# A change to a kernel

A Trainium2 kernel in raw Bass. Each change is traced through the code before it is run; then its result is given, and at the end why.

## The inputs

From the reference program:

~~~python
D_MODEL = 1024
BATCH = 1
SEQ = 1024
DEPTH = 1
MIX_WIDTH = D_MODEL
ATTN_HEAD_DIM = 64
ATTN_WIDTH = MIX_WIDTH // 2
ATTN_HEADS = ATTN_WIDTH // ATTN_HEAD_DIM
ATTN_KV_HEADS = ATTN_HEADS // 4
ATTN_KV_WIDTH = ATTN_KV_HEADS * ATTN_HEAD_DIM
WINDOW = 128
ATTN_BLOCK = 128
HGRN_KEY_DIM = 128
HGRN_WIDTH = MIX_WIDTH - ATTN_WIDTH
HGRN_HEADS = HGRN_WIDTH // HGRN_KEY_DIM
HGRN_VAL_DIM = HGRN_WIDTH // HGRN_HEADS
HGRN_KEY_WIDTH = HGRN_HEADS * HGRN_KEY_DIM
CHUNK = 64
IN_SPLITS = (ATTN_WIDTH, ATTN_KV_WIDTH, ATTN_KV_WIDTH, HGRN_KEY_WIDTH, HGRN_KEY_WIDTH, HGRN_WIDTH, HGRN_WIDTH)
IN_COLS = sum(IN_SPLITS)
IN_OFFSETS = tuple(int(s) for s in np.cumsum(IN_SPLITS)[:-1])
D_FF = ((8 * D_MODEL) // 3 + 255) // 256 * 256
CONV_WIDTH = 3
N_MOD = 6
EPS = 1e-6
POOL_WIDTH = D_MODEL // 2
POOL_WINDOWS = (2, 4, 8, 16)
N_POOL_GROUPS = len(POOL_WINDOWS)
POOL_GROUP_DIM = POOL_WIDTH // N_POOL_GROUPS
DIFF_HEAD_DIM = 64
N_DIFF_HEADS = D_MODEL // (4 * DIFF_HEAD_DIM)
def setup_inputs(seed=0):
    out = dict(first_inputs(seed))
    for name, value in second_inputs(seed + 1).items():
        if name != "x":
            out[name + "_2"] = value
    return out
def setup_inputs(seed=0):
    import zlib
    import numpy as np
    out = dict(_drawn_inputs(seed))
    spreads = {}
    factors = {'mix_norm_g': 3.098,
     'attn_sinks': 64.0,
     'attn_out_g': 9.968,
     'hgrn_lb_logits': 6.619,
     'hgrn_out_g': 5.482,
     'ffn_norm_g': 3.048,
     'conv_b': 8.0,
     'lam_q1_2': 5.934,
     'lam_k1_2': 5.034,
     'lam_q2_2': 64.0,
     'lam_k2_2': 64.0}
    for name, (base, spread) in spreads.items():
        noise = np.random.default_rng([zlib.crc32(name.encode()), seed]).standard_normal(out[name].shape)
        drawn = base * np.exp(spread * noise) if base else spread * noise
        out[name] = jnp.asarray(drawn.astype(out[name].dtype))
    for name, factor in factors.items():
        out[name] = (out[name] * factor).astype(out[name].dtype)
    return out
~~~

## The kernel

This version passes the check below. Parts that the changes do not touch are left out, as marked.

~~~python
import numpy as np
import concourse.bass as bass
from concourse import mybir
from concourse.alu_op_type import AluOpType as ALU
F32 = mybir.dt.float32
F32R = mybir.dt.float32r
U32 = mybir.dt.uint32
ACT = mybir.ActivationFunctionType
AX = mybir.AxisListType
P = 128
D = 1024
T = 1024
KD = D // P
NB = T // P
# ... lines 15 to 18 left out
EPS = 1e-6
HEADS = 4
DH = 64
WINDOWS = (2, 4, 8, 16)
LEVELS = 7
NEG = -1e30
FAR = 1e32
F_TINY = 2.0 ** -63
SLOPE_STEP = 2.0 ** (-8.0 / HEADS)
LAMBDA_INIT = 0.2
T_F, T_Q, T_I, T_G, T_QA, T_KA, T_VA = 0, 4, 8, 12, 16, 20, 21
IN_TILES = 22
T_LN = 22
ATTN_UNITS = 6
M_SHIFT, M_SCALE, M_GATE, M_SHIFT_F, M_SCALE_F, M_GATE_F = (8 * n for n in range(6))
ADA_CHUNK = 512
# ... lines 35 to 40 stand in the diff
for _name, _width in (("c", 8), ("ada_b", 48), ("mix_g", 8), ("b_in", 22), ("attn_g", 4), ("lb0", 4), ("lb1", 4),
                      ("hgrn_g", 4), ("ffn_g", 8), ("cw0", FT), ("cw1", FT), ("cw2", FT), ("cb", FT), ("final_g", 8),
                      ("pool_scale", 4), ("subln", 1), ("pre_g", 8), ("post_g", 8), ("fpre_g", 8), ("fpost_g", 8)):
    COLS[_name] = (_n, _width)
    _n += _width
NCOLS = _n
C_IDENT, C_AMASK, C_LMASK, C_DIST = 0, 128, 384, 384 + LEVELS * 64
C_CNT = C_DIST + T
NCONST = C_CNT + 4 * 16
U_IN, U_OUT = 0, IN_TILES
U_FFN1 = U_OUT + KD
U_POOL = U_FFN1 + 6 * FG
U_Q = U_POOL + 4
U_BR_A = U_Q + 4
U_KV = U_BR_A + 4
U_GATE = U_KV + 8
# ... lines 57 to 61 left out
def build(nc, wstream, x_t, ada, cols_d, const_d, sinks_d, lams_d, pool_mix, x_spill, out, upto=99):
# ... lines 63 to 80 left out
    eps = small("eps", 1)
# ... lines 82 to 91 left out
    rms = small("rms", 8)
    rinv = small("rinv", 8)
    ms3 = small("ms3", 8)
# ... lines 95 to 122 left out
    ada_first = at("ada_first", [P, ADA_FIRST, KD, ADA_CHUNK], F32, A0)
# ... lines 124 to 133 left out
    def xk(name, shape, dtype, kib):
        return at(name, shape, dtype, XW0 + int(kib * K))
    ada_rest = xk("ada_rest", [P, KD, ADA_CHUNK], F32, 4 * T_G)
    at_p = [xk(f"at_p{j}", [P, T], F32, 88 + 4 * j) for j in range(2)]
    at_pt_s = [xk("at_pt0", [P, T], F32, 96), xw[:, T_VA, :]]
    va_tok = xk("va_tok", [P, NB, P], F32, 100)
    at_qs = xk("at_qs", [P, HALF], F32, 104)
    at_ks = xk("at_ks", [P, 256], F32, 106)
    ada_acc4 = wk("ada_acc4", [P, ADA_FIRST, ADA_CHUNK], F32, 4)
    sq = [wk(f"sq{s}", [P, T], F32, 64 + 4 * s) for s in range(2)]
    sq_sum = wk("sq_sum", [P, T], F32, 0)
    sg = [wk(f"sg{s}", [P, T], F32, 4 + 4 * s) for s in range(2)]
    sg_sum = wk("sg_sum", [P, T], F32, 12)
    y_acc = wk("y_acc", [P, KD, T], F32, 4)
    conv_u = wk("conv_u", [P, T], F32, 32)
    silu_u = wk("silu_u", [P, T], F32, 36)
# ... lines 150 to 160 stand in the diff
    gate_b = xk("gate_b", [P, KD, T], F32, 48)
    df_kv = xk("df_kv", [P, HEADS, 2, T], F32, 52)
    df_e = [xk(f"df_e{c}", [P, T], F32, 84 + 4 * c) for c in range(2)]
    df_at = xk("df_at", [P, NB, P], F32, 92)
    df_k = xk("df_k", [P, T], F32, 96)
    gate_t = [xk(f"gate_t{s}", [P, HALF], F32, 100 + 2 * s) for s in range(2)]
    df_q = xk("df_q", [P, 2, P], F32, 104)
    vt = xk("vt", [P, 4, T], F32, 84)
    do_hi = xk("do_hi", [P, 4, T], F32R, 80)
    do_lo = xk("do_lo", [P, 4, T], F32R, 0)
    y2 = xk("y2", [P, KD, T], F32, 48)
    post_t = [wk(f"post_t{s}", [P, T], F32, 8 + 4 * s) for s in range(2)]
    mix_t = [wk(f"mix_t{s}", [P, T], F32, 64 + 4 * s) for s in range(2)]
    ps = [nc.alloc_psum_tensor(f"ps{s}", [P, T], F32) for s in range(4)]
    ident = const[:, C_IDENT:C_IDENT + P]
    def score_bank(lv):
# ... lines 177 to 183 left out
    def sem(name):
        return nc.alloc_semaphore(name)
# ... lines 186 to 205 left out
    ada_first_ready = [sem(f"ada_first_ready{j}") for j in range(ADA_FIRST)]
    cond_ready, ones_ready, eps_ready = sem("cond_ready"), sem("ones_ready"), sem("eps_ready")
    ada_first_acc, ada_first_sum, mod_first = sem("ada_first_acc"), sem("ada_first_sum"), sem("mod_first")
    ada_rest_ready, ada_rest_acc, ada_rest_sum, mod_rest = (sem("ada_rest_ready"), sem("ada_rest_acc"),
                                                            sem("ada_rest_sum"), sem("mod_rest"))
    sq_ready, sq_added, stat_ready, rms_ready, rinv_ready, rb_ready = (
        sem("sq_ready"), sem("sq_added"), sem("stat_ready"), sem("rms_ready"), sem("rinv_ready"), sem("rb_ready"))
# ... lines 213 to 217 left out
        sem(n) for n in ("hg_k", "hg_b", "hg_d", "hg_qe", "hg_e", "hg_qem", "hg_kem", "hg_p"))
    hg_vs, hg_vt, hg_v, hg_kt, hg_ktok, hg_kv, hg_ss, hg_s, hg_cp, hg_dg, hg_dc, hg_o, hg_sq = (
        sem(n) for n in ("hg_vs", "hg_vt", "hg_v", "hg_kt", "hg_ktok", "hg_kv", "hg_ss", "hg_s", "hg_cp", "hg_dg",
                         "hg_dc", "hg_o", "hg_sq"))
# ... lines 222 to 224 left out
        sem(n) for n in ("at_q", "at_s", "at_m", "at_e", "at_t", "at_pt", "at_o", "at_done"))
    at_sq, at_on, at_ot = sem("at_sq"), sem("at_on"), sem("at_ot")
    mixed_hi, mixed_ready = sem("mixed_hi"), sem("mixed_ready")
    x_back = sem("x_back")
    out_free = sem("out_free")
    ffn = [{n: sem(f"ffn{b}_{n}") for n in ("conv0", "conv", "silu", "act", "hi", "act_ready", "dn_full",
                                            "dn_free")} for b in (1, 2)]
    fin_x, fin_ms, sg_ready, sg_added = sem("fin_x"), sem("fin_ms"), sem("sg_ready"), sem("sg_added")
    spilled = sem("spilled")
    pl_free, pl_w, pl_pooled, pl_mixed, pl_hi, pl_ready = (
        sem(n) for n in ("pl_free", "pl_w", "pl_pooled", "pl_mixed", "pl_hi", "pl_ready"))
    ba_full, ba_free = sem("ba_full"), sem("ba_free")
    gate_full, gate_tanh, gate_used = sem("gate_full"), sem("gate_tanh"), sem("gate_used")
    q_free, kv_free = sem("q_free"), sem("kv_free")
    vd_t, vd_ready, df_qs, df_s, df_m, df_ex, df_a, df_t, df_atr, df_pv, df_oc = (
        sem(n) for n in ("vd_t", "vd_ready", "df_qs", "df_s", "df_m", "df_ex", "df_a", "df_t", "df_atr",
                         "df_pv", "df_oc"))
# ... lines 242 to 249 stand in the diff
    fin_out, stored = sem("fin_out"), sem("stored")
    dve_chain, act_chain, pool_chain = sem("dve_chain"), sem("act_chain"), sem("pool_chain")
    block_cm = nc.Block()
    block = block_cm.__enter__()
    @block.sync
    def _(sp):
        def load_unit(u, s, first=False):
            if not first:
                sp.wait_ge(w_split, 2 * u - 2)
            sp.dma_start(raw[s][:, :], wstream[u, :, :]).then_inc(raw_ready[s], 16)
        def load_ada(j, first=False):
            if not first:
                sp.wait_ge(ada_rest_sum, j)
            sp.dma_start(ada_rest[:, :, :], ada[ADA_FIRST + j, :, :, :]).then_inc(ada_rest_ready, 16)
        sp.dma_start(cols[:, :], cols_d).then_inc(cols_ready, 16)
        for j in range(2):
# ... lines 266 to 273 stand in the diff
                load_unit(2 * i + s, s)
            load_ada(i)
        with sp.Fori(ADA_REST, UPTO.get(upto, UNITS) // 2) as i:
            for s in range(2):
                load_unit(2 * i + s, s)
    @block.gpsimd
    def _(pool):
        pool.memset(ones[:, :], 1.0).then_inc(ones_ready, 1)
        pool.memset(eps[:, :], EPS).then_inc(eps_ready, 1)
        def add_squares(src, total, ready, added, count):
            for k in range(KD):
                pool.wait_ge(ready, count + k + 1)
                if k == 0:
                    pool.tensor_copy(total[:, :], src[0][:, :]).then_inc(added, 1)
                else:
                    pool.wait_ge(added, count + k)
                    pool.tensor_tensor(total[:, :], total[:, :], src[k % 2][:, :], ALU.add).then_inc(added, 1)
        add_squares(sq, sq_sum, sq_ready, sq_added, 0)
        pool.wait_ge(ones_ready, 1)
        def split(u, s, i, first=False):
# ... lines 294 to 319 left out
                pool.tensor_tensor(dst[:, :, 1, :], b4[:, :, 1, :], mid, ALU.subtract).then_inc(hg_d, 1)
        if upto < 3:
            return
        pool.wait_ge(hg_inv, 2)
        for g in range(HEADS):
            o_g = xw[:, T_QA + g, :].rearrange("p (n f) -> p n f", n=NB)
            pool.tensor_tensor(o_g, o_g, at_rinv[:, :].rearrange("p (n a) -> p n a", a=1).broadcast_to([P, NB, P]),
                               ALU.mult).then_inc(at_on, 1)
        def splits(first, end):
            with pool.Fori(first // 2, min(end, UPTO.get(upto, UNITS)) // 2) as i:
                for s in range(2):
                    split(2 * i + s, s, i)
        splits(IN_TILES + 2, U_POOL)
        if upto < 5:
            return
        add_squares(sg, sg_sum, sg_ready, sg_added, 0)
# ... lines 336 to 343 stand in the diff
            for k in range(nk):
                wsl = slice(off + k * P, off + (k + 1) * P)
                a, z = start and k == 0, stop and k == nk - 1
                for h in range(2):
                    sl = slice(h * HALF, (h + 1) * HALF)
                    pe.matmul(ps_out[:, sl], w_hi[s][:, wsl], hi[:, first_k + k, sl], start=a, stop=False)
                    pe.matmul(ps_out[:, sl], w_hi[s][:, wsl], lo[:, first_k + k, sl], start=False, stop=False)
                for h in range(2):
                    sl = slice(h * HALF, (h + 1) * HALF)
                    mm = pe.matmul(ps_out[:, sl], w_lo[s][:, wsl], hi[:, first_k + k, sl], start=False, stop=z)
            return mm
        def gemm_pair(i, u0, hi, lo, free):
            for s in range(2):
                pe.wait_ge(w_split, 2 * (2 * i + (u0 + s)) + 2)
                pe.wait_ge(free, 2 * i + (s + 1))
                unit_tile(ps[s], s, KD, 0, hi, lo).then_inc(unit_done, 1)
# ... lines 360 to 381 left out
        def gemm(units, u0, hi, lo, free, first=0):
            with pe.Fori(first, units // 2) as i:
                gemm_pair(i, u0, hi, lo, free)
        def branch(u0, hi, lo, full, free):
            with pe.Fori(0, 2) as i:
                for s in range(2):
                    pe.wait_ge(w_split, 2 * (2 * i + (u0 + s)) + 2)
                    for n in range(2):
                        pe.wait_ge(free, 4 * i + (2 * s + n + 1))
                        unit_tile(ps[n], s, 4, n * 4 * P, hi, lo).then_inc(unit_done if n else full, 1)
        def token_sums(dst, src):
            for j in range(NB):
                mm = pe.matmul(dst[:, j:j + 1], src[:, j * P:(j + 1) * P], ones[:, :], start=True, stop=True)
            return mm
        def spread(dst, src):
            for j in range(NB):
                mm = pe.matmul(dst[:, j * P:(j + 1) * P], src[:, j:j + 1].broadcast_to([P, P]), ident,
# ... lines 399 to 405 stand in the diff
        def transposes(dst, src, n=NB):
            for j in range(n):
                mm = pe.transpose(dst[:, j * P:(j + 1) * P], src[:, j * P:(j + 1) * P], ident)
            return mm
# ... lines 410 to 417 stand in the diff
        def ada_chunk(j):
            pe.wait_ge(ada_rest_acc, j + 1)
            for n in range(4):
                mm = pe.matmul(ps[3][:, HALF + n:HALF + n + 1], ada_rest[:, 0, n * P:(n + 1) * P], ones[:, :],
                               start=True, stop=True)
            mm.then_inc(ada_rest_sum, 1)
        pe.wait_ge(mod_first, 1)
        first_pair(U_IN, h_hi, h_lo, h_ready, 0)
        ada_chunk(0)
        with pe.Fori(1, ATTN_UNITS // 2) as i:
            gemm_pair(i, U_IN, h_hi, h_lo, in_free)
            ada_chunk(i)
        pe.wait_ge(in_free, 2 + 1)
        transposes(ps[2], xw[:, T_VA, :]).then_inc(va_t, 1)
        def fill(n, f):
            if f % 2 == 0:
# ... lines 434 to 437 left out
        def window(n, first=False, with_ada=False):
# ... lines 439 to 483 left out
        window(0, first=True, with_ada=True)
# ... lines 485 to 489 left out
        if upto < 2:
# ... lines 491 to 536 left out
        if upto < 3:
# ... lines 538 to 551 left out
        gemm(KD, U_OUT, h_hi, h_lo, out_free, first=1)
        norm(1)
        if upto < 5:
            return
        def ffn_phase(f, u0, hready):
# ... lines 557 to 563 left out
                    if n % 4 == 0:
                        pe.wait_ge(w_split, 2 * unit + 2 * s + 2)
                    if n >= 2:
                        pe.wait_ge(f["dn_free"], 8 * i + (n - 9))
                    unit_tile(ps[2 + n % 2], s, 2, (n % 4) * 2 * P, act_hi, act_lo).then_inc(
                        unit_done if n % 4 == 3 else f["dn_full"], 1)
            first_pair(u0, h_hi, h_lo, h_ready, hready)
            for k in range(2):
                up(1, k, u0 + 2 + k)
            with pe.Fori(1, FG) as i:
                pe.wait_ge(f["act"], 2 * i - 1)
                for k in range(2):
                    up(0, k, 6 * i + (u0 + k - 2))
                down(i, 6 * i + u0)
                for k in range(2):
                    pe.wait_ge(f["dn_free"], 8 * i + (k - 1))
# ... lines 580 to 586 stand in the diff
        pe.wait_ge(rinv_ready, 4)
        spread(ps[2], rinv3).then_inc(rb_ready, 1)
        spread(ps[3], rinv).then_inc(rb_ready, 1)
        if upto < 6:
            return
        first_pair(U_POOL, h_hi, h_lo, h_ready, 2 * KD)
        gemm(4, U_POOL, h_hi, h_lo, pl_free, first=1)
        gemm(4, U_Q, h_hi, h_lo, q_free)
        pe.wait_ge(pl_w, 16)
        for g in range(4):
            pe.wait_ge(pl_pooled, g + 1)
            pe.wait_ge(pl_ready, g - 1) if g >= 2 else None
            for h in range(2):
                mm = pe.matmul(half(ps[2 + g % 2], h), pool_w[:, g, :], half(pool_d[:, g, :], h), start=True,
                               stop=True)
            mm.then_inc(pl_mixed, 1)
        pe.wait_ge(pl_ready, 4)
        branch(U_BR_A, br_hi, br_lo, ba_full, ba_free)
        if upto < 7:
# ... lines 606 to 640 left out
                pe.wait_ge(df_atr, NB * h + (i + 1))
                if i:
                    pe.wait_ge(df_oc, NB * h + i)
                for kc in range(i + 1):
                    mm = pe.matmul(ps[3][:, 0:P], df_at[:, kc, :], df_kv[:, h, 1, kc * P:(kc + 1) * P],
                                   start=(kc == 0), stop=(kc == i))
                mm.then_inc(df_pv, 1)
                if i + 1 < NB:
                    gate_half(h, i + 1)
        for h in range(HEADS):
            pe.wait_ge(df_on, h + 1)
            transposes(ps[h], qo[:, h, :]).then_inc(df_ot, 1)
        if upto < 8:
            return
        pe.wait_ge(do_ready, 4)
        branch(U_BR_B, do_hi, do_lo, bb_full, bb_free)
# ... lines 657 to 663 stand in the diff
        norm(6)
    @block.scalar
    def _(act):
        chain = Chain(act, act_chain)
        def root_table():
            act.wait_ge(eps_ready, 1)
            act.activation(warm[:, :], eps[:, :], ACT.Sqrt)
        def squares(n, src, ready, gain=None):
            root_table()
# ... lines 673 to 679 stand in the diff
                        act.wait_ge(sg_added, k - 1)
                    act.activation(sg[k % 2][:, :], src[:, k, :], ACT.Square, scale=gain(k)).then_inc(sg_ready, 1)
        def norm(n, src, ready, gain=None):
            squares(n, src, ready, gain)
            act.wait_ge(stat_ready, n + 1)
            act.activation(rms[:, :], ps[3][:, 0:NB], ACT.Sqrt, bias=eps[:, :], scale=1.0 / D).then_inc(rms_ready, 1)
        def norm_split(m, shift=None):
            for k in range(KD):
                act.wait_ge(nrm_scaled, KD * m + k + 1)
                act.activation(h_hi[:, k, :], sq[k % 2][:, :], ACT.Identity,
                               bias=(mod[:, shift + k:shift + k + 1] if shift is not None else 0.0)).then_inc(nrm_hi, 1)
        act.dma_start(const[:, :], const_d).then_inc(const_ready, 16)
        act.dma_start(sinks[:, :], sinks_d.partition_broadcast(P)).then_inc(sinks_loaded, 16)
        act.dma_start(lams[:, :], lams_d.partition_broadcast(P)).then_inc(lam_loaded, 16)
        act.wait_ge(cols_ready, 16)
        act.activation(cond[:, :], col("c", 0, 8), ACT.Silu).then_inc(cond_ready, 1)
        act.wait_ge(eps_ready, 1)
        norm(0, x, lambda k: act.wait_ge(x_ready[k // 4], 16))
# ... lines 698 to 703 left out
        for s, t in enumerate((T_VA, T_KA)):
            act.wait_ge(unit_done, U_IN + s + 1)
            act.activation(xw[:, t, :], ps[s][:, :], ACT.Identity, bias=col("b_in", t)).then_inc(in_free, 1)
        with act.Fori(1, ATTN_UNITS // 2) as i:
            for s in range(2):
                act.wait_ge(unit_done, 2 * i + (U_IN + s + 1))
                act.wait_ge(cols_ready, 16)
                act.activation(xw[:, 2 * i + (T_QA + s - 2), :], ps[s][:, :], ACT.Identity,
                               bias=colv("b_in")[:, 2 * i + (T_QA + s - 2), :]).then_inc(in_free, 1)
# ... lines 713 to 715 left out
        def window(n, first=False):
            lo = P if first else 0
            def exps(j):
                act.wait_ge(at_m, 2 * n + (j + 1))
                for g in range(HEADS):
                    part = at_p[j][:, g * 256 + lo:(g + 1) * 256]
                    act.activation(part, part, ACT.Exp, bias=at_neg[:, 4 * j + g:4 * j + g + 1],
# ... lines 723 to 727 left out
            def filled(f):
# ... lines 729 to 734 left out
                act.activation(xw[:, 2 * n + s, hf * HALF:(hf + 1) * HALF], half(ps[3], 1), ACT.Identity,
                               bias=colv("b_in")[:, 2 * n + s, :]).then_inc(fill_used, 1)
# ... lines 737 to 744 left out
        window(0, first=True)
# ... lines 746 to 751 left out
        for h in range(HEADS):
            act.activation(xw[:, T_F + h, :], xw[:, T_F + h, :], ACT.Identity, scale=one_minus_lb[:, h:h + 1],
                           bias=lb[:, h:h + 1]).then_inc(hg_act, 1)
        with act.Fori(ADA_BLOCKS, NB) as n:
            window(n)
        if upto < 2:
# ... lines 758 to 765 left out
        def finish(h):
# ... lines 767 to 769 left out
            for c in range(NB):
                sl = slice(c * P, (c + 1) * P)
                ins = act.activation(hb[:, 14, sl], ps[2][:, sl], ACT.Square, accum_out=hg_part[:, c:c + 1])
# ... lines 773 to 777 left out
        def head(h, first=False):
# ... lines 779 to 799 left out
        head(0, first=True)
        for n in range(NB):
            ins = act.activation(half(xw[:, T_KA + n // 2 % 2, :], n % 2).rearrange("p (g f) -> p g f", g=HEADS),
                                 o_blocks[:, n, :, :], ACT.Square, accum_out=at_ssq[:, n:n + 1])
# ... lines 804 to 811 left out
        if upto < 3:
# ... lines 813 to 816 left out
        act.activation(hg_rms[:, :], hg_ssq[:, :], ACT.Sqrt, bias=eps[:, :], scale=1.0 / P).then_inc(hg_root, 1)
        act.activation(at_rms[:, :], at_ssq[:, :], ACT.Sqrt, bias=eps[:, :], scale=1.0 / (4 * P)).then_inc(hg_root, 1)
        for h in range(HEADS):
# ... lines 820 to 822 left out
            act.activation(h_hi[:, 2 * h + 1, :], ps[2 + h % 2][:, :], ACT.Copy, scale=col("attn_g", h)).then_inc(mixed_hi, 1)
        if upto < 4:
            return
        norm(1, x, lambda k: act.wait_ge(out_free, 2 + k + 1))
        norm_split(1, M_SHIFT_F)
        if upto < 5:
            return
        def ffn_phase(f, conv, u0):
            def tile(i, t, tail=False):
                act.wait_ge(unit_done, u0 + 2 * t + 1 if tail else 6 * i + (u0 + 4 * t - 1))
                if conv:
                    act.wait_ge(cols_ready, 16)
                    act.activation(conv_u[:, :], ps[2 * t][:, :], ACT.Identity, scale=colv("cw2")[:, 2 * i + t, :],
                                   bias=colv("cb")[:, 2 * i + t, :]).then_inc(f["conv0"], 1)
# ... lines 837 to 844 left out
            for t in range(2):
                tile(0, t, tail=True)
            with act.Fori(1, FG) as i:
                for t in range(2):
                    tile(i, t)
        ffn_phase(ffn[0], True, U_FFN1)
        norm(2, x, lambda k: act.wait_ge(ffn[0]["dn_free"], 8 * (FG - 1) + k + 1), gain=lambda k: col("final_g", k))
        act.wait_ge(fin_ms, 1)
        act.activation(rms3[:, :], ms3[:, :], ACT.Sqrt, bias=eps[:, :], scale=1.0 / D).then_inc(rms_ready, 1)
        norm_split(2)
        if upto < 6:
            return
        act.wait_ge(fin_x, KD)
        act.dma_start(x_spill, x).then_inc(spilled, 16)
        act.dma_start(pool_w[:, :, :], pool_mix).then_inc(pl_w, 16)
        act.sem_inc(pl_free, 2)
# ... lines 861 to 867 stand in the diff
        with act.Fori(0, 2) as i:
            for s in range(2):
                act.wait_ge(unit_done, 2 * i + (U_Q + s + 1))
                act.wait_ge(spilled, 16)
                act.activation(qo[:, 2 * i + s, :], ps[s][:, :], ACT.Copy, scale=DH ** -0.5).then_inc(q_free, 1)
        for g in range(4):
            act.wait_ge(pl_mixed, g + 1)
            act.activation(br_hi[:, g, :], ps[2 + g % 2][:, :], ACT.Copy, scale=col("pool_scale", g)).then_inc(pl_hi, 1)
        act.wait_ge(q_free, 2 + 4)
        act.sem_inc(ba_free, 2)
        with act.Fori(0, KD // 2) as i:
            for s in range(2):
                if s:
                    act.wait_ge(unit_done, i + (U_BR_A + 1))
                else:
                    act.wait_ge(ba_full, i + 1)
                act.wait_ge(spilled, 16)
                act.activation(gated[:, 2 * i + s, :], ps[s][:, :], ACT.Copy, scale=0.5).then_inc(ba_free, 1)
        if upto < 7:
# ... lines 887 to 901 left out
        with act.Fori(0, HEADS) as h:
            act.activation(df_k[:, :], df_kv[:, h, 0, :], ACT.Copy)
            act.activation(df_q[:, 0, :], qo[:, h, 0:P], ACT.Copy).then_inc(df_qs, 1)
            for i in range(NB):
                nk = (i + 1) * P
                act.wait_ge(df_m, NB * h + (i + 1))
                for c in range(2):
                    ins = act.activation(df_e[c][:, 0:nk], df_e[c][:, 0:nk], ACT.Exp, bias=df_neg[:, c:c + 1],
# ... lines 910 to 918 left out
                act.activation(gate_t[i % 2][:, :], half(ps[3], 1), ACT.Tanh, scale=0.5).then_inc(gate_tanh, 1)
# ... lines 920 to 923 left out
        for h in range(2, HEADS):
            for i in range(NB):
                sl = slice(i * P, (i + 1) * P)
                ins = act.activation(vt[:, h, sl], qo[:, h, sl], ACT.Square, accum_out=df_ssq[:, NB * h + i:NB * h + i + 1])
        ins.then_inc(df_sq, 1)
        act.wait_ge(df_sq, 2)
        act.activation(df_rms[:, :], df_ssq[:, :], ACT.Sqrt, bias=eps[:, :], scale=1.0 / P).then_inc(df_root, 1)
        if upto < 8:
            return
        act.wait_ge(lam_exp, 2)
        for h in range(HEADS):
            act.wait_ge(df_ot, h + 1)
            act.activation(do_hi[:, h, :], ps[h][:, :], ACT.Copy, scale=subln8[:, :]).then_inc(do_hi_ready, 1)
        for n in range(KD):
            act.wait_ge(bb_free, 2 + n + 1)
            act.activation(h_hi[:, n, :], gated[:, n, :], ACT.Copy).then_inc(mx_hi, 1)
        act.wait_ge(mx_ready, KD)
        act.dma_start(x, x_spill).then_inc(x_back2, 16)
        act.sem_inc(o2_free, 2)
        def out2_tile(k):
            act.wait_ge(unit_done, U_OUT2 + k + 1)
# ... lines 945 to 958 stand in the diff
    def _(dve):
        chain = Chain(dve, dve_chain)
        def add_square(n, k):
            m = KD * SQ_RUN[n]
            dve.wait_ge(sq_ready, m + k + 1)
# ... lines 964 to 970 stand in the diff
                add_square(n, k)
            dve.wait_ge(rms_ready, n + 1)
            dve.reciprocal(rinv[:, :], rms[:, :]).then_inc(rinv_ready, 1)
            dve.wait_ge(rb_ready, n + 1)
        def norm_split(m, src, gain, shift=None):
            def low(k):
                dve.wait_ge(nrm_hi, KD * m + k + 1)
                if shift is None:
                    ins = dve.tensor_tensor(h_lo[:, k, :], sq[k % 2][:, :], h_hi[:, k, :].bitcast(F32), ALU.subtract)
                else:
                    ins = dve.scalar_tensor_tensor(h_lo[:, k, :], sq[k % 2][:, :], mod[:, shift + k:shift + k + 1],
                                                   h_hi[:, k, :].bitcast(F32), ALU.add, ALU.subtract)
                ins.then_inc(h_ready, 1)
            for k in range(KD):
                if k >= 2:
                    low(k - 2)
                    dve.wait_ge(h_ready, KD * m + k - 1)
                dve.scalar_tensor_tensor(sq[k % 2][:, :], src[:, k, :], gain(k), ps[2][:, :], ALU.mult,
# ... lines 989 to 991 left out
        def ada_sum(dst, src, inc=None):
            w = ADA_CHUNK // 2
            for k in range(KD):
                for hh in range(2):
                    sl = slice(hh * w, (hh + 1) * w)
                    if k == 0:
                        ins = dve.tensor_scalar(dst[:, sl], src[:, k, sl], cond[:, 0:1], None, ALU.mult)
                    else:
                        chain.wait(1)
                        ins = dve.scalar_tensor_tensor(dst[:, sl], src[:, k, sl], cond[:, k:k + 1], dst[:, sl],
                                                       ALU.mult, ALU.add)
                    if inc is not None and k == KD - 1 and hh == 1:
                        ins.then_inc(inc, 1)
                    else:
                        chain.step(ins)
        dve.wait_ge(cols_ready, 16)
# ... lines 1008 to 1014 stand in the diff
        chain.step(dve.tensor_tensor(mod[:, 0:16], ps[3][:, 16:32], col("ada_b", 0, 16), ALU.add))
        chain.wait()
        dve.scalar_tensor_tensor(gain_m[:, :], mod[:, M_SCALE:M_SCALE + 8], 1.0, col("mix_g", 0, 8), ALU.add,
                                 ALU.mult).then_inc(mod_first, 1)
        dve.wait_ge(mod_first, 1)
        norm_split(0, x, lambda k: gain_m[:, k:k + 1], M_SHIFT)
        dve.wait_ge(lam_loaded, 16)
        chain.step(dve.tensor_tensor(one_minus_lb[:, :], col("lb0", 0, 4), col("lb1", 0, 4), ALU.subtract))
        chain.step(dve.tensor_tensor_reduce(lams[:, 0:64], lams[:, 0:64], lams[:, 64:128], 1.0, 0.0, ALU.mult,
                                            ALU.add, lam_s[:, 0:1]))
        dve.tensor_tensor_reduce(lams[:, 128:192], lams[:, 128:192], lams[:, 192:256], 1.0, 0.0, ALU.mult,
                                 ALU.add, lam_s[:, 1:2]).then_inc(lam_ready, 1)
        dve.wait_ge(lam_exp, 2)
        chain.step(dve.tensor_scalar(one_minus_lb[:, :], lb[:, :], -1.0, 1.0, ALU.mult, ALU.add))
        chain.step(dve.tensor_tensor(neg_lam[:, :], lam_s[:, 3:4], lam_s[:, 2:3], ALU.subtract))
        chain.step(dve.tensor_scalar(subln8[:, :], col("subln"), 1.0 - LAMBDA_INIT, None, ALU.mult))
        chain.wait()
        chain.step(dve.tensor_scalar(neg_lam[:, :], neg_lam[:, :], -LAMBDA_INIT, None, ALU.add))
# ... lines 1033 to 1035 left out
        def ada_products(j):
            dve.wait_ge(ada_rest_ready, 16 * j + 16)
            ada_sum(ada_rest[:, 0, :], ada_rest, ada_rest_acc)
        def ada_mod(j):
            dve.wait_ge(ada_rest_sum, j + 1)
            dve.tensor_tensor(mod_v[:, j, :], ps[3][:, HALF:HALF + 4], ada_b_v[:, j, :], ALU.add).then_inc(mod_rest, 1)
# ... lines 1042 to 1056 left out
        def window(n, first=False, with_ada=False):
# ... lines 1058 to 1063 left out
            for j in range(2):
                hd = slice(4 * j, 4 * j + 4)
                dve.wait_ge(at_s, 2 * n + (j + 1))
                chain.step(dve.tensor_tensor(p_v[j][:, :, lo:], ps[j][:, :].rearrange("p (g t) -> p g t", g=HEADS)[:, :, lo:],
                                             amask[:, :, lo:].broadcast_to([P, HEADS, w]), ALU.add))
                chain.wait()
                chain.step(dve.tensor_reduce(at_max[:, hd], p_v[j][:, :, lo:], AX.X, ALU.max))
# ... lines 1071 to 1077 left out
            for j in range(2):
                hd = slice(4 * j, 4 * j + 4)
                dve.wait_ge(at_e, 2 * n + (j + 1))
                chain.step(dve.tensor_tensor(at_sum[:, hd], at_sum[:, hd], at_es[:, hd], ALU.add))
# ... lines 1082 to 1091 left out
        window(0, first=True, with_ada=True)
# ... lines 1093 to 1097 left out
        dve.scalar_tensor_tensor(gain_f[:, :], mod[:, M_SCALE_F:M_SCALE_F + 8], 1.0, col("ffn_g", 0, 8), ALU.add,
# ... lines 1099 to 1103 left out
        if upto < 2:
# ... lines 1105 to 1136 left out
        def state_step(h, c):
# ... lines 1138 to 1142 left out
            ins = dve.scalar_tensor_tensor(state[:, (c + 1) * P:(c + 2) * P], state[:, c * P:(c + 1) * P],
                                           chunk_decay[:, c:c + 1], ps[2][:, c * P:(c + 1) * P], ALU.mult, ALU.add)
# ... lines 1145 to 1150 left out
        with dve.Fori(0, HEADS) as h:
            chain.enter(h, NB - 2)
            dve.tensor_scalar(k_f, xw[:, T_F + h, :], -1.0, 1.0, ALU.mult, ALU.add).then_inc(hg_k, 1)
            dve.wait_ge(g_ready, h + 1)
            dve.tensor_tensor_scan(b_c, resets, xw[:, T_LN + h, :], 0.0, ALU.mult, ALU.add).then_inc(hg_b, 1)
# ... lines 1156 to 1186 left out
        if upto < 3:
# ... lines 1188 to 1217 left out
        if upto < 4:
# ... lines 1219 to 1224 left out
        for n in range(KD):
            dve.wait_ge(unit_done, U_OUT + n + 1)
            dve.scalar_tensor_tensor(x[:, n, :], ps[n % 2][:, :], gate_m[:, n:n + 1], x[:, n, :],
                                     ALU.mult, ALU.add).then_inc(out_free, 1)
            if n:
                add_square(1, n - 1)
        norm(1)
        norm_split(1, x, lambda k: gain_f[:, k:k + 1], M_SHIFT_F)
        if upto < 5:
            return
        def ffn_phase(f, conv, u0, last_norm, residual):
            def product(i, t, first=False):
                u, v = ps[2 * t], ps[2 * t + 1]
                if conv:
                    dve.wait_ge(f["conv0"], 2 * i + (t + 1))
                    chain.step(dve.scalar_tensor_tensor(conv_u[:, 1:], u[:, 0:T - 1], colv("cw1")[:, 2 * i + t, :],
                                                        conv_u[:, 1:], ALU.mult, ALU.add))
                    chain.wait()
                    dve.scalar_tensor_tensor(conv_u[:, 2:], u[:, 0:T - 2], colv("cw0")[:, 2 * i + t, :],
                                             conv_u[:, 2:], ALU.mult, ALU.add).then_inc(f["conv"], 1)
# ... lines 1245 to 1275 left out
        ffn_phase(ffn[0], True, U_FFN1, 2,
                  lambda n, acc: dve.scalar_tensor_tensor(x[:, n, :], acc[:, :], gate_f[:, n:n + 1], x[:, n, :],
                                                          ALU.mult, ALU.add))
        add_square(2, KD - 1)
        chain.step(dve.tensor_tensor(gain_3[:, :], col("final_g", 0, 8), col("pre_g", 0, 8), ALU.mult))
        dve.wait_ge(rms_ready, 3)
        dve.reciprocal(rinv[:, :], rms[:, :]).then_inc(rinv_ready, 1)
        dve.wait_ge(rinv_ready, 3)
        chain.step(dve.tensor_tensor(ms3[:, :], rinv[:, :], rinv[:, :], ALU.mult))
        chain.wait()
        dve.tensor_tensor(ms3[:, :], ms3[:, :], ps[3][:, NB:2 * NB], ALU.mult).then_inc(fin_ms, 1)
        dve.wait_ge(rms_ready, 4)
        chain.step(dve.reciprocal(rinv3[:, :], rms3[:, :]))
        chain.wait()
        dve.tensor_tensor(rinv3[:, :], rinv3[:, :], rinv[:, :], ALU.mult).then_inc(rinv_ready, 1)
        dve.wait_ge(rb_ready, 3)
        norm_split(2, x, lambda k: gain_3[:, k:k + 1])
        dve.wait_ge(rb_ready, 4)
# ... lines 1294 to 1296 left out
        if upto < 6:
            return
        dve.wait_ge(pl_free, 2 + 4)
        for g, w in enumerate(WINDOWS):
            p = pool_p[:, g, :]
# ... lines 1302 to 1304 left out
            for r in range(g + 1):
# ... lines 1306 to 1309 left out
                chain.step(dve.tensor_tensor(dst[:, sh:], src[:, sh:], src[:, 0:T - sh], ALU.add))
# ... lines 1311 to 1315 left out
            dve.tensor_tensor(pool_d[:, g, 0:16], edge, p[:, 0:16], ALU.subtract)
            dve.scalar_tensor_tensor(pool_d[:, g, 16:], src[:, 16:], 1.0 / w, p[:, 16:], ALU.mult,
# ... lines 1318 to 1322 left out
        if upto < 7:
            return
        dve.wait_ge(vd_ready, 4)
        bias = const[:, C_DIST:C_DIST + T]
# ... lines 1327 to 1331 left out
        def diff_head(h, gate):
            for i in range(NB):
# ... lines 1334 to 1339 left out
                for c in range(2):
                    chain.step(dve.tensor_tensor_reduce(df_e[c][:, 0:nk], ps[c][:, 0:nk], bias[:, T - nk:T], 1.0,
                                                        -3e38, ALU.add, ALU.max, df_max[:, c:c + 1]))
# ... lines 1343 to 1354 left out
                dve.scalar_tensor_tensor(df_e[0][:, 0:nk], df_e[1][:, 0:nk], df_ratio[:, :], df_e[0][:, 0:nk],
                                         ALU.mult, ALU.add).then_inc(df_a, 1)
                dve.wait_ge(gate_tanh, NB * h + (i + 2))
                gate(4 * h + i // 2, i % 2, gate_t[i % 2]).then_inc(gate_used, 1)
            chain.step(dve.tensor_scalar(bias, bias, SLOPE_STEP, None, ALU.mult))
            diff_out(h, NB - 1)
            dve.wait_ge(df_oc, NB * h + NB)
        def gate_a(n, hf, t):
            sl = slice(hf * HALF, (hf + 1) * HALF)
            return dve.scalar_tensor_tensor(gated[:, n, sl], t[:, :], 1.0, gated[:, n, sl], ALU.add, ALU.mult)
        def gate_b_tile(n, hf, t):
            return dve.tensor_scalar(gate_b[:, n - KD, hf * HALF:(hf + 1) * HALF], t[:, :], 1.0, None, ALU.add)
        for first, gate in ((0, gate_a), (HEADS // 2, gate_b_tile)):
# ... lines 1368 to 1371 left out
        for h in range(2):
            for i in range(NB):
                sl = slice(i * P, (i + 1) * P)
                ins = dve.tensor_tensor_reduce(vt[:, h, sl], qo[:, h, sl], qo[:, h, sl], 1.0, 0.0, ALU.mult, ALU.add,
# ... lines 1376 to 1384 left out
        if upto < 8:
# ... lines 1386 to 1389 left out
                                     ALU.mult, ALU.subtract).then_inc(do_ready, 1)
        dve.sem_inc(bb_free, 2)
        def mixed_low(n):
            dve.wait_ge(mx_hi, n + 1)
            dve.tensor_tensor(h_lo[:, n, :], gated[:, n, :], h_hi[:, n, :].bitcast(F32),
                              ALU.subtract).then_inc(mx_ready, 1)
        for n in range(KD):
            if n % 2:
                dve.wait_ge(unit_done, U_BR_B + n // 2 + 1)
            else:
                dve.wait_ge(bb_full, n // 2 + 1)
            chain.step(dve.scalar_tensor_tensor(mix_t[n % 2][:, :], ps[n % 2][:, :], 0.5, gate_b[:, n, :], ALU.mult,
                                                ALU.mult))
            chain.wait()
            dve.tensor_tensor(gated[:, n, :], gated[:, n, :], mix_t[n % 2][:, :], ALU.add).then_inc(bb_free, 1)
            if n:
# ... lines 1406 to 1425 stand in the diff
            return
        dve.memset(y_acc[:, :, :], 0.0).then_inc(y_zero, 1)
        dve.wait_ge(y_zero, 1)
        ffn_phase(ffn[1], False, U_FFN2, 6,
                  lambda n, acc: dve.tensor_tensor(y_acc[:, n, :], y_acc[:, n, :], acc[:, :], ALU.add))
        norm(6)
        post(1, y_acc, "fpost_g", sq)
    block_cm.__exit__(None, None, None)
def constants():
    t = np.zeros((P, NCONST), np.float32)
    r = np.arange(P)
    t[:, C_IDENT:C_IDENT + P] = np.eye(P)
    rel = P + r[:, None] - np.arange(2 * P)[None, :]
    t[:, C_AMASK:C_AMASK + 2 * P] = np.where((rel >= 0) & (rel < P), 0.0, NEG)
    for lv in range(LEVELS):
        m = P >> (lv + 1)
# ... lines 1442 to 1454 left out
def branch_units(w):
    u = up_units(w)
    return u.reshape(KD // 2, 2, P, HALF).transpose(0, 2, 1, 3).reshape(KD // 2, P, D)
def ffn_units(first, second, down):
    a, b = up_units(first), up_units(second)
    d = down.reshape(FG, 2, P, 2, 4, P).transpose(0, 3, 2, 4, 1, 5).reshape(FT, P, D)
# ... lines 1461 to 1464 left out
def kernel(**inputs):
# ... lines 1466 to 1468 left out
    heads = np.arange(D // 2).reshape(2, HEADS, DH).transpose(1, 0, 2).reshape(-1)
# ... lines 1470 to 1483 left out
    assert wstream.shape == (UNITS, P, D)
# ... lines 1485 to 1491 left out
    arrays = {
        "wstream": wstream,
        "x_t": v["x"][0].T.reshape(KD, P, T).transpose(1, 0, 2),
        "ada": v["ada_w"][0].reshape(KD, P, ADA_FIRST + ADA_REST, ADA_CHUNK).transpose(2, 1, 0, 3),
# ... lines 1496 to 1510 left out
    return np.ascontiguousarray(y.transpose(1, 0, 2).reshape(D, T).T).reshape(1, T, D)
~~~

## The check

Each version is built for the chip and then run in the instruction-level simulator with its race detector on. The run must end, and the outputs must be finite and agree with the reference within bounds. A version can fail by a data race, a semaphore race, a deadlock, NaN or inf, wrong values, a read of memory that it has not written, or a refusal by the build. The simulator fills memory that was never written with NaN and refuses most reads of bytes that still belong to an earlier tile. The race detector takes semaphore waits and drains, with what follows from them, as order. Queue order serves between TensorE's matmuls and transposes, except in the row-tile case below; on another engine it does not order a compute instruction's write after an earlier compute instruction's read, whatever the distance. It also counts as data races, when nothing orders them, two engines on one PSUM bank and 32-partition quadrant, reads included; two matmuls from different row tiles of one tiling mode into one bank and quadrant; and two Pool instructions in which different Q7 cores both read or both write the same 16 partitions, the cores being counted from each operand's start partition. A wait on an engine's compute instruction covers its earlier compute instructions. Most reads of SBUF or PSUM bytes last written under another tensor's name are refused, padding included.

## Change 1, to the kernel above

~~~diff
--- before.py
+++ after.py
@@ -35,6 +35,7 @@
 ADA_FIRST = 4
 ADA_REST = 8
 SQ_RUN = {0: 0, 1: 1, 2: 2, 4: 3, 5: 4, 6: 5}
+ADD_RUN = {0: 0, 1: 1, 2: 2, 4: 3, 6: 4}
 ADA_BLOCKS = ADA_REST - 3
 COLS = {}
 _n = 0
@@ -150,11 +151,11 @@
     act_f = wk("act_f", [P, T], F32, 40)
     act_hi = wk("act_hi", [P, 2, T], F32R, 44)
     act_lo = wk("act_lo", [P, 2, T], F32R, 52)
-    pool_p = xk("pool_p", [P, 4, T], F32, 16)
     gated = xk("gated", [P, KD, T], F32, 16)
     br_hi = xk("br_hi", [P, 4, T], F32R, 48)
     br_lo = xk("br_lo", [P, 4, T], F32R, 64)
-    pool_d = xk("pool_d", [P, 4, T], F32, 80)
+    pool_d = xk("pool_d", [P, 4, T], F32, 32)
+    pool_p = xk("pool_p", [P, 4, T], F32, 80)
     pool_s = [xk(f"pool_s{s}", [P, T], F32, 96 + 4 * s) for s in range(2)]
     pool_w = xk("pool_w", [P, 4, P], F32, 104)
     qo = xk("qo", [P, 4, T], F32, 0)
@@ -242,8 +243,8 @@
     df_sq, df_root, df_on, df_ot = (sem(n) for n in ("df_sq", "df_root", "df_on", "df_ot"))
     do_hi_ready, do_ready = sem("do_hi_ready"), sem("do_ready")
     bb_full, bb_free, mx_hi, mx_ready = (sem(n) for n in ("bb_full", "bb_free", "mx_hi", "mx_ready"))
-    o2_free, x_back2, post_scaled, post_added = (
-        sem(n) for n in ("o2_free", "x_back2", "post_scaled", "post_added"))
+    o2_free, x_back2, post_scaled, post_even, post_odd, tile_sums, sums_ready = (
+        sem(n) for n in ("o2_free", "x_back2", "post_scaled", "post_even", "post_odd", "tile_sums", "sums_ready"))
     lam_ready, lam_exp = sem("lam_ready"), sem("lam_exp")
     lam_loaded, sinks_loaded = sem("lam_loaded"), sem("sinks_loaded")
     y_zero = sem("y_zero")
@@ -266,8 +267,8 @@
             sp.dma_start(x[:, 4 * j:4 * j + 4, :], x_t[:, 4 * j:4 * j + 4, :]).then_inc(x_ready[j], 16)
         for j in range(ADA_FIRST):
             sp.dma_start(ada_first[:, j, :, :], ada[j, :, :, :]).then_inc(ada_first_ready[j], 16)
-            if j % 2:
-                load_unit(j // 2, j // 2, first=True)
+            if j >= ADA_FIRST - 2:
+                load_unit(j - 2, j - 2, first=True)
         load_ada(0, first=True)
         with sp.Fori(1, ADA_REST) as i:
             for s in range(2):
@@ -336,8 +337,15 @@
         splits(U_POOL, U_FFN2 + 2)
         if upto < 8:
             return
-        add_squares(sq, sq_sum, sq_ready, sq_added, KD * SQ_RUN[5])
+        pool.wait_ge(x_back2, 16)
+        def post_odd_tiles(m, tmp):
+            for k in range(1, KD, 2):
+                pool.wait_ge(post_scaled, KD * m + k + 1)
+                pool.tensor_tensor(x[:, k, :], x[:, k, :], tmp[k % 2][:, :], ALU.add).then_inc(post_odd, 1)
+        post_odd_tiles(0, post_t)
         splits(U_FFN2 + 2, UNITS)
+        if upto >= 9:
+            post_odd_tiles(1, sq)
     @block.tensor
     def _(pe):
         def unit_tile(ps_out, s, nk, off, hi, lo, first_k=0, start=True, stop=True):
@@ -399,7 +407,7 @@
                                start=True, stop=True)
             return mm
         def norm(n):
-            pe.wait_ge(sq_added, KD * (SQ_RUN[n] + 1))
+            pe.wait_ge(sq_added, KD * (ADD_RUN[n] + 1))
             token_sums(ps[3], sq_sum).then_inc(stat_ready, 1)
             pe.wait_ge(rinv_ready, n + 1)
             spread(ps[2], rinv).then_inc(rb_ready, 1)
@@ -410,8 +418,9 @@
         pe.wait_ge(ones_ready, 1)
         pe.wait_ge(const_ready, 16)
         norm(0)
-        pe.wait_ge(ada_first_acc, 1)
         for j in range(16):
+            if j % 4 == 0:
+                pe.wait_ge(ada_first_acc, j // 4 + 1)
             mm = pe.matmul(ps[3][:, 16 + j:17 + j], ada_acc4[:, j // 4, (j % 4) * P:(j % 4 + 1) * P], ones[:, :],
                            start=True, stop=True)
         mm.then_inc(ada_first_sum, 1)
@@ -580,7 +589,7 @@
                     up(1, k, 6 * i + (u0 + 2 + k))
             down(FG, u0 + 6 * FG - 2)
         ffn_phase(ffn[0], U_FFN1, KD)
-        pe.wait_ge(sq_added, KD * (SQ_RUN[2] + 1))
+        pe.wait_ge(sq_added, KD * (ADD_RUN[2] + 1))
         token_sums(ps[3], sq_sum)
         pe.wait_ge(sg_added, KD)
         token_sums(ps[3][:, NB:], sg_sum).then_inc(stat_ready, 2)
@@ -657,7 +666,11 @@
         first_pair(U_OUT2, h_hi, h_lo, mx_ready, 0, dst=(ps[2], ps[3]))
         gemm(KD, U_OUT2, h_hi, h_lo, o2_free, first=1)
         norm(4)
-        norm(5)
+        for k in range(KD):
+            pe.wait_ge(sq_ready, KD * SQ_RUN[5] + k + 1)
+            token_sums(ps[3][:, NB * (k + 1):], sq[k % 2]).then_inc(tile_sums, 1)
+        pe.wait_ge(rinv_ready, 6)
+        spread(ps[2], rinv).then_inc(rb_ready, 1)
         if upto < 9:
             return
         ffn_phase(ffn[1], U_FFN2, 3 * KD)
@@ -673,7 +686,7 @@
             for k in range(KD):
                 ready(k)
                 if k >= 2:
-                    act.wait_ge(sq_added, KD * SQ_RUN[n] + k - 1)
+                    act.wait_ge(sq_added, KD * ADD_RUN[n] + k - 1)
                 act.activation(sq[k % 2][:, :], src[:, k, :], ACT.Square).then_inc(sq_ready, 1)
                 if gain is not None:
                     if k >= 2:
@@ -861,7 +874,7 @@
         with act.Fori(0, 2) as i:
             for s in range(2):
                 act.wait_ge(unit_done, 2 * i + (U_POOL + s + 1))
-                act.wait_ge(spilled, 16)
+                act.wait_ge(eps_ready, 1)
                 act.activation(pool_p[:, 2 * i + s, :], ps[s][:, :], ACT.Copy).then_inc(pl_free, 1)
         act.wait_ge(pl_free, 2 + 4)
         act.sem_inc(q_free, 2)
@@ -945,14 +958,21 @@
             act.activation(y2[:, k, :], ps[k % 2 if k >= 2 else 2 + k][:, :], ACT.Copy).then_inc(o2_free, 1)
             act.wait_ge(o2_free, 2 + k + 1)
         norm(4, y2, out2_tile)
-        norm(5, x, lambda k: act.wait_ge(post_added, k + 1))
+        root_table()
+        for k in range(KD):
+            act.wait_ge(post_odd if k % 2 else post_even, k // 2 + 1)
+            if k >= 2:
+                act.wait_ge(tile_sums, k - 1)
+            act.activation(sq[k % 2][:, :], x[:, k, :], ACT.Square).then_inc(sq_ready, 1)
+        act.wait_ge(sums_ready, 1)
+        act.activation(rms[:, :], ms3[:, :], ACT.Sqrt, bias=eps[:, :], scale=1.0 / D).then_inc(rms_ready, 1)
         norm_split(3)
         if upto < 9:
             return
         ffn_phase(ffn[1], False, U_FFN2)
         norm(6, y_acc, lambda k: act.wait_ge(ffn[1]["dn_free"], 8 * (FG - 1) + k + 1))
         for k in range(KD):
-            act.wait_ge(post_added, KD + k + 1)
+            act.wait_ge(post_odd if k % 2 else post_even, KD // 2 + k // 2 + 1)
             act.dma_start(out[:, k, :], x[:, k, :]).then_inc(stored, 16)
         act.wait_ge(stored, 16 * KD)
     @block.vector
@@ -964,7 +984,7 @@
             if k == 0:
                 dve.tensor_copy(sq_sum[:, :], sq[0][:, :]).then_inc(sq_added, 1)
             else:
-                dve.wait_ge(sq_added, m + k)
+                dve.wait_ge(sq_added, KD * ADD_RUN[n] + k)
                 dve.tensor_tensor(sq_sum[:, :], sq_sum[:, :], sq[k % 2][:, :], ALU.add).then_inc(sq_added, 1)
         def norm(n, added=KD - 1):
             for k in range(added, KD):
@@ -1008,7 +1028,7 @@
         dve.wait_ge(cond_ready, 1)
         for j in range(ADA_FIRST):
             dve.wait_ge(ada_first_ready[j], 16)
-            ada_sum(ada_acc4[:, j, :], ada_first[:, j, :, :], ada_first_acc if j == ADA_FIRST - 1 else None)
+            ada_sum(ada_acc4[:, j, :], ada_first[:, j, :, :], ada_first_acc)
             if j == ADA_FIRST - 2:
                 norm(0, added=KD)
         dve.wait_ge(ada_first_sum, 1)
@@ -1406,20 +1426,22 @@
                 mixed_low(n - 1)
         mixed_low(KD - 1)
         def post(m, y, gain, tmp):
+            def add(k):
+                dve.wait_ge(post_scaled, KD * m + k + 1)
+                dve.tensor_tensor(x[:, k, :], x[:, k, :], tmp[k % 2][:, :], ALU.add).then_inc(post_even, 1)
             for k in range(KD):
                 if k >= 2:
-                    dve.wait_ge(post_added, KD * m + k - 1)
+                    dve.wait_ge(post_odd if k % 2 else post_even, KD // 2 * m + k // 2)
                 dve.scalar_tensor_tensor(tmp[k % 2][:, :], y[:, k, :], col(gain, k), ps[2][:, :], ALU.mult,
                                          ALU.mult).then_inc(post_scaled, 1)
-                if k:
-                    dve.wait_ge(post_scaled, KD * m + k)
-                    dve.tensor_tensor(x[:, k - 1, :], x[:, k - 1, :], tmp[(k - 1) % 2][:, :],
-                                      ALU.add).then_inc(post_added, 1)
-            dve.wait_ge(post_scaled, KD * m + KD)
-            dve.tensor_tensor(x[:, KD - 1, :], x[:, KD - 1, :], tmp[(KD - 1) % 2][:, :], ALU.add).then_inc(post_added, 1)
+                if k % 2:
+                    add(k - 1)
         norm(4, added=0)
         dve.wait_ge(x_back2, 16)
         post(0, y2, "post_g", post_t)
+        dve.wait_ge(tile_sums, KD)
+        dve.tensor_reduce(ms3[:, :], ps[3][:, NB:NB * (KD + 1)].rearrange("p (k j) -> p j k", k=KD), AX.X,
+                          ALU.add).then_inc(sums_ready, 1)
         norm(5, added=KD)
         norm_split(3, x, lambda k: col("fpre_g", k))
         if upto < 9:
~~~

### Trace

1. The diff, in order.
 - `ADD_RUN` is new: run indices for `sq_added`, without norm 5. `SQ_RUN` is kept.
 - `pool_p` moves from xk 16 to xk 80; `pool_d` moves from xk 80 to xk 32. Each is 16 KiB.
 - Semaphore `post_added` becomes `post_even` and `post_odd`; `tile_sums` and `sums_ready` are new.
 - SP: units 0 and 1 load after ada chunks 2 and 3.
 - Pool: the `add_squares` of norm 5 goes; `post_odd_tiles` comes, for both posts.
 - PE: `norm` waits by `ADD_RUN`; `ada_first_acc` is waited once per ada chunk; norm 2 waits by `ADD_RUN`; norm 5 becomes eight `token_sums` into `ps[3]` plus a spread.
 - ACT: `squares` uses `ADD_RUN`; the pool_p copy waits `eps_ready` instead of `spilled`; norm 5 is written out; the output loop waits even/odd.
 - DVE: `add_square` uses `ADD_RUN`; `ada_sum` increments on every j; `post` is split; a `tensor_reduce` fills `ms3`.

2. `sq_added` counts. Norms 0, 1, 2 and 4 give 8 each, which is 32 before norm 6. `ADD_RUN[6]` = 4 gives base 32, so at k=1 the DVE waits 33, which k=0 supplied. PE norm(6) waits 8*5 = 40, and the total is 40. `sq_ready` still has runs 0, 1, 2, 4, 5, 6. `SQ_RUN[5]` = 4 gives base 32 and `SQ_RUN[6]` = 5 gives 40. Both agree.

3. The pool_p/pool_d swap. Does the dropped `spilled` wait expose x? The copies `qo` at xk 0 and `gated` at xk 16 keep the wait, which fits an x at xk 0 to 32, though the line that places x is left out. `pool_p` at 80 to 96 and `pool_d` at 32 to 48 lie outside that. The old users of 80 to 96 are probably the FFN activations, whose last reader, PE `down`, is earlier than the `unit_done` of `U_POOL` that ACT waits for. `pool_d` shares bytes with `gated[4..7]`. ACT writes those after `ba_full` or a `unit_done` of the branch, and PE issues the branch after the `pl_mixed` matmuls that read `pool_d`. `df_e` and `vt` over `pool_p` come after PE has waited for every `pl_pooled`. No clash shows in the printed lines.

4. SP hunk. j=2 gives `load_unit(0, 0)` and j=3 gives `load_unit(1, 1)`: same slots, same counts.

5. The ada hunk. `ada_first_acc` now reaches 4; PE waits 1, 2, 3, 4 at j = 0, 4, 8, 12. The last product of j = 0, 1 and 2 no longer goes through `chain.step`. The next j starts at k=0 with two steps of its own, and k=1, hh=0 does `chain.wait(1)`, which covers its own hh=0. The matmuls write `ps[3]` columns 16 to 31 in a bank from which ACT reads columns 0 to 7. PE has already waited `rinv_ready` 1 in norm(0), after that read. It is ordered.

6. Post split, m=0. DVE: k=0 scales into `post_t[0]` (post_scaled 1); k=1 into `post_t[1]` (2), then add(0) gives post_even 1. k=2 waits post_even 1, k=3 waits post_odd 1, k=7 waits post_odd 3. Pool waits x_back2 16, then post_scaled 2, 4, 6, 8. With m=1 the bases are 4 for the two add semaphores and 8 for `post_scaled`; totals 8, 8 and 16. The output loop waits 4 + k//2 + 1, at most 8. These close.

7. Norm 5 on ACT and PE. ACT k=0 waits post_even 1; DVE had finished norm 4's `sq` reads by then. k=2 waits tile_sums 1, so PE has read `sq[0]`. PE waits sq_ready 33 to 40. Destination columns are 8(k+1) to 8(k+1)+7, so 8 to 71, all in bank 0 of `ps[3]`. Each matmul starts and stops alone; the Trainium skill's PSUM page says `first_mm` clears bits and not data, so earlier columns survive. ACT's norm 4 read of `ps[3]` precedes its increment to sq_ready 33. DVE reads columns 8 to 71 after tile_sums 8, while PE waits rinv_ready 6. The reduce output [P, 8] matches `ms3`, and one PSUM input is legal on VectorE.

8. The counters that the old norm(5) raised. `rms_ready`: 1, 2, 3, 4, 5, then 6 from the new ACT line. `rinv_ready`: norms 0 and 1 give 2, norm 2 gives 3 and 4, norm 4 gives 5, DVE norm(5) gives 6. `rb_ready`: 1, 2, 4, 5, then 6 from the new spread. All three continue.

9. And `stat_ready`? The old PE `norm(n)` contains `token_sums(ps[3], sq_sum).then_inc(stat_ready, 1)`. Its increments were norm 0 to 1, norm 1 to 2, `then_inc(stat_ready, 2)` at norm 2 to 4, norm 4 to 5, norm 5 to 6, norm 6 to 7. The new PE block increments `tile_sums` and `rb_ready` only. After norm 4 it stays at 5, and PE norm(6) raises it to 6.

10. Who waits? ACT `norm` still has `act.wait_ge(stat_ready, n + 1)`. For norm(4) that is 5, which is met. The rewritten norm 5 on ACT waits `sums_ready` and does not touch `stat_ready`. `norm(6, y_acc, ...)` waits 7. The old total was exactly 7 from printed lines, so no unseen increment is implied. ACT stands at 7 with the semaphore at 6.

11. What follows. PE norm(6) after its token sums waits rinv_ready 7, which DVE gives only after rms_ready 7, which ACT gives after the missed wait. DVE waits rms_ready 7, Pool waits post_scaled 10. All four stop, and the output DMAs behind ACT are never issued.

12. Weighing. The swap, the split adds and the bank-0 tile sums show orders that hold. The short `stat_ready` count is independent of schedule and reached on every full run. The forecast is a hang at norm 6.

Verdict before the run: it deadlocks (chance of passing: 3 in 100).

### Result

The version deadlocked.

~~~text
DeadlockException: Deadlock detected!
simulate(): machine quiescent with 54 timeline(s) still parked — deadlock:
  core 0 I-4847: parked on SemWait { wait: SyncWait { sync_type: semaphore, id: 126, ant_name: Some("rinv_ready"), wait_mode: sem_ge_imm, wait_value: Some(7), wait_reg: None }, receive_overhead_ns: 29 }
  core 0 I-490: parked on SemWait { wait: SyncWait { sync_type: semaphore, id: 238, ant_name: Some("post_scaled"), wait_mode: sem_ge_imm, wait_value: Some(10), wait_reg: None }, receive_overhead_ns: 35 }
[cut]
~~~

## Trying a fix

Steps 9 to 11 found this: `stat_ready` ends at 6 against ACT's 7. Printed, PE's `rinv_ready` 7 and Pool's `post_scaled` 10 follow; the cut hides ACT. A repair can supply the sixth increment; the tile-sum reduction can carry it, replacing `sums_ready`.

~~~diff
--- before.py
+++ after.py
@@ -244,6 +244,6 @@
     do_hi_ready, do_ready = sem("do_hi_ready"), sem("do_ready")
     bb_full, bb_free, mx_hi, mx_ready = (sem(n) for n in ("bb_full", "bb_free", "mx_hi", "mx_ready"))
-    o2_free, x_back2, post_scaled, post_even, post_odd, tile_sums, sums_ready = (
-        sem(n) for n in ("o2_free", "x_back2", "post_scaled", "post_even", "post_odd", "tile_sums", "sums_ready"))
+    o2_free, x_back2, post_scaled, post_even, post_odd, tile_sums = (
+        sem(n) for n in ("o2_free", "x_back2", "post_scaled", "post_even", "post_odd", "tile_sums"))
     lam_ready, lam_exp = sem("lam_ready"), sem("lam_exp")
     lam_loaded, sinks_loaded = sem("lam_loaded"), sem("sinks_loaded")
@@ -965,5 +965,5 @@
                 act.wait_ge(tile_sums, k - 1)
             act.activation(sq[k % 2][:, :], x[:, k, :], ACT.Square).then_inc(sq_ready, 1)
-        act.wait_ge(sums_ready, 1)
+        act.wait_ge(stat_ready, 6)
         act.activation(rms[:, :], ms3[:, :], ACT.Sqrt, bias=eps[:, :], scale=1.0 / D).then_inc(rms_ready, 1)
         norm_split(3)
@@ -1442,5 +1442,5 @@
         dve.wait_ge(tile_sums, KD)
         dve.tensor_reduce(ms3[:, :], ps[3][:, NB:NB * (KD + 1)].rearrange("p (k j) -> p j k", k=KD), AX.X,
-                          ALU.add).then_inc(sums_ready, 1)
+                          ALU.add).then_inc(stat_ready, 1)
         norm(5, added=KD)
         norm_split(3, x, lambda k: col("fpre_g", k))
~~~

The reduction raises `stat_ready` from 5 to 6, and PE norm(6) raises it to 7, so ACT's last wait is met. PE's increment follows `rinv_ready` 6, which DVE gives after the reduction, so the two incrementing engines stay ordered. The remaining risk is a fault hidden behind the hang, in the second post's counts or in the moved pool tiles, whose neighbours are partly left out; the printed orders hold, so a pass is likely. Chance of passing: 88 in 100.

The patched version passed the check.

The pass confirms that the missing `stat_ready` increment caused the hang and that no second fault lay behind it in the check; the patched version was not run on a chip. The patch cures the fault. It adds no wait, gives up no part of the change and only drops `sums_ready`. The printed lines show no other short count. No run tested the buffer swap or the other hunks alone.

## Why change 1 failed

The rule comes from the code: each wait in the shared ACT helper is an absolute count, `act.wait_ge(stat_ready, n + 1)`, so the norms before it must have contributed their increments. Before the change, PE's `norm(5)` did so through the helper's own `token_sums`. A chip would hang as well: the debugging page of the Trainium skill lists an unsatisfiable semaphore wait among the usual causes. No chip run is given.

The trace in hindsight. The forecast before the run was right. Steps 9 and 10 decided it, and both hold; step 11 named in advance the two waits that the message prints.

Step 3 rested on the left-out placement of x and guessed the earlier users of xk 80 to 96 ("probably the FFN activations"). Step 5 relied on a `Chain` class that is not printed. The patched version keeps the buffer swap, the per-chunk `ada_first_acc` and the even/odd split, so the check accepts them together; the deadlocked run alone did not settle them for its later part.

To carry over. When a specialised block replaces one call of a helper whose waits are absolute counts, list every semaphore the old call raised and recount each against every later wait on it, not only within the new block.
